# A change to a kernel

A Trainium2 kernel in raw Bass. Each change is traced through the code before it is run; then its result is given, and at the end why.

## The inputs

From the reference program:

~~~python
D_MODEL = 2048
BATCH = 1
SEQ = 128
DEPTH = 1
DEC_BATCH = 1
DEC_SEQ = 512
PAST_LEN = 256
GRID_W = 64
N_HEADS = 16
N_KV_HEADS = 4
HEAD_DIM = 128
Q_GROUP = N_HEADS // N_KV_HEADS
ATTN_WIDTH = N_HEADS * HEAD_DIM
KV_WIDTH = N_KV_HEADS * HEAD_DIM
WINDOW = 128
BLOCK = 128
CONV_WIDTH = D_MODEL // 2
CONV_KERNEL = 31
N_EXPERTS = 16
D_EXPERT = D_MODEL // 2
EC_FACTOR = 2
ROPE_BASE = 10000.0
EPS = 1e-6
N_MOD = 6
NEG = -1e30
SPLITS = (2 * CONV_WIDTH,
          2 * CONV_WIDTH + ATTN_WIDTH,
          2 * CONV_WIDTH + ATTN_WIDTH + KV_WIDTH,
          2 * CONV_WIDTH + ATTN_WIDTH + 2 * KV_WIDTH,
          2 * CONV_WIDTH + ATTN_WIDTH + 2 * KV_WIDTH + D_MODEL)
IN_COLS = 2 * CONV_WIDTH + ATTN_WIDTH + 2 * KV_WIDTH + 2 * D_MODEL
kernel_name = "hybrid_diffusion_conformer_swa_ec_step"
_drawn_inputs = setup_inputs
def setup_inputs(seed: int = 0) -> dict:
    key = jax.random.key(seed)
    ks = jax.random.split(key, 32)
    f32 = jnp.float32
    nrm = lambda k, shp, s: jax.random.normal(k, shp, f32) * s
    D = D_MODEL
    return {
        "x_prompt": nrm(ks[0], (BATCH, SEQ, D), 1.0),
        "x_sample": nrm(ks[1], (DEC_BATCH, DEC_SEQ, D), 1.0),
        "c": nrm(ks[2], (DEC_BATCH, D), 1.0),
        "cache_k": nrm(ks[3], (DEC_BATCH, DEPTH, PAST_LEN, N_KV_HEADS, HEAD_DIM), 1.0),
        "cache_v": nrm(ks[4], (DEC_BATCH, DEPTH, PAST_LEN, N_KV_HEADS, HEAD_DIM), 1.0),
        "c_ctx": nrm(ks[5], (D,), 1.0),
        "w_ada": nrm(ks[6], (DEPTH, D, N_MOD * D), 0.5 * D ** -0.5),
        "b_ada": nrm(ks[7], (DEPTH, N_MOD * D), 0.01),
        "norm1_g": 1.0 + nrm(ks[8], (DEPTH, D), 0.01),
        "w_in": nrm(ks[9], (DEPTH, D, IN_COLS), D ** -0.5),
        "conv_dw": nrm(ks[10], (DEPTH, CONV_KERNEL, CONV_WIDTH), CONV_KERNEL ** -0.5),
        "conv_dw_b": nrm(ks[11], (DEPTH, CONV_WIDTH), 0.01),
        "conv_ln_g": 1.0 + nrm(ks[12], (DEPTH, CONV_WIDTH), 0.01),
        "conv_ln_b": nrm(ks[13], (DEPTH, CONV_WIDTH), 0.01),
        "w_conv_out": nrm(ks[14], (DEPTH, CONV_WIDTH, D), CONV_WIDTH ** -0.5),
        "attn_sink": nrm(ks[15], (DEPTH, N_HEADS), 0.5),
        "w_attn_out": nrm(ks[16], (DEPTH, ATTN_WIDTH, D), ATTN_WIDTH ** -0.5),
        "w_out": nrm(ks[17], (DEPTH, D, D), D ** -0.5),
        "norm2_g": 1.0 + nrm(ks[18], (DEPTH, D), 0.01),
        "w_router": nrm(ks[19], (DEPTH, D, N_EXPERTS), D ** -0.5),
        "b_router": nrm(ks[20], (DEPTH, N_EXPERTS), 0.01),
        "w_exp_gate": nrm(ks[21], (DEPTH, N_EXPERTS, D, D_EXPERT), D ** -0.5),
        "w_exp_up": nrm(ks[22], (DEPTH, N_EXPERTS, D, D_EXPERT), D ** -0.5),
        "w_exp_down": nrm(ks[23], (DEPTH, N_EXPERTS, D_EXPERT, D), D_EXPERT ** -0.5),
        "final_norm_g": 1.0 + nrm(ks[24], (D,), 0.01),
    }
def setup_inputs(seed=0):
    import zlib
    import numpy as np
    out = dict(_drawn_inputs(seed))
    spreads = {}
    factors = {'cache_k': 6.151,
     'cache_v': 5.115,
     'b_ada': 4.327,
     'norm1_g': 5.971,
     'conv_dw_b': 8.0,
     'conv_ln_g': 8.0,
     'conv_ln_b': 8.0,
     'attn_sink': 8.0,
     'norm2_g': 8.0,
     'b_router': 8.0,
     'final_norm_g': 5.661}
    for name, (base, spread) in spreads.items():
        noise = np.random.default_rng([zlib.crc32(name.encode()), seed]).standard_normal(out[name].shape)
        drawn = base * np.exp(spread * noise) if base else spread * noise
        out[name] = __import__('jax').numpy.asarray(drawn.astype(out[name].dtype))
    for name, factor in factors.items():
        out[name] = (out[name] * factor).astype(out[name].dtype)
    return out
~~~

## The kernel

This version passes the check below. Parts that the changes do not touch are left out, as marked.

~~~python
import concourse.bass as bass
from concourse import mybir
from concourse.alu_op_type import AluOpType as ALU
F32 = mybir.dt.float32
F32R = mybir.dt.float32r
U32 = mybir.dt.uint32
ACT = mybir.ActivationFunctionType
AX = mybir.AxisListType.X
ds = bass.ds
D = 2048
KT = D // 128
NL = 512
NC = 128
N = NL + NC
# ... lines 15 to 18 left out
CT = CW // 128
TAPS = 31
PAD = TAPS // 2
NE = 16
FT = (D // 2) // 128
CAPL, CAPC = 2 * NL // NE, 2 * NC // NE
CAP = CAPL + CAPC
# ... lines 26 to 28 left out
HALF = N // 2
ZW = PAD + NL + 2 * PAD + NC + PAD
CO = ZW - 2 * PAD
UNIT = 2048
RAW, SPL = 4, 2
A1, QN, GN, SN, TN, CN, ON = 2 * KT, 24, 16, 32, 16, 8, 16
ADA = 6 * KT
U = 4
US = 8
G_Q = A1 - 2
LAG = 4
G_S = A1 + 2
KH = KT // 2
# ... lines 42 to 47 left out
G_T = G_S + 3 * SN
G_C = G_T + TN
G_O = G_C + CN
G_E = G_O + ON
CREDIT = SPL
CONDW = 62
SLOTS = CAP
PIECES = 2 * KT + 2 * FT
# ... lines 56 to 64 stand in the diff
    return j // 2 + (KT if j % 2 else 0)
def raw_use(first, stride, body, i, k):
    at = first + stride * k
    return at % RAW, at // RAW + i * (body * stride // RAW)
def build(nc, a, out):
    def sem(name):
        return nc.alloc_semaphore(name)
# ... lines 72 to 78 left out
    def at(name, shape, dtype, offset):
        offset = (offset + 31) // 32 * 32
        names[name] = nc.alloc_sbuf_tensor_at(name, shape, dtype, offset=offset)
        size = 4
        for x in shape[1:]:
            size *= x
        assert offset + size <= Z0, (name, offset + size)
        return names[name], offset + size
# ... lines 87 to 104 left out
    ident, o = at("ident", [128, 128], F32, o)
# ... lines 106 to 122 left out
    nrm, _ = at("nrm", [128, 4, 8], F32, o - 2 * N * 4)
# ... lines 124 to 126 left out
    att8, _ = at("att8", [128, 8, N], F32, o)
# ... lines 128 to 156 left out
    t3s, _ = at("t3s", [128, KH, HALF], F32, R0)
    t3lo, o = at("t3lo", [128, KH, HALF], F32R, R0)
    t1hi, o = at("t1hi", [128, KH, HALF], F32R, o)
    t1s, _ = at("t1s", [128, KH, HALF], F32, o)
    t1lo, o = at("t1lo", [128, KH, HALF], F32R, o)
    t2hi, o = at("t2hi", [128, KH, HALF], F32R, o)
    t2s, _ = at("t2s", [128, KH, HALF], F32, o)
# ... lines 164 to 166 left out
    hls, _ = at("hls", [128, KT, N], F32, X0 + KT * N * 4)
# ... lines 168 to 175 left out
    ls1, _ = at("ls1", [128, 672], F32, Y0 + CT * ZW * 4)
    ls2, _ = at("ls2", [128, 672], F32, Y0 + CT * ZW * 4 + 2688)
    ls3, _ = at("ls3", [128, 672], F32, Y0 + CT * ZW * 4 + 2 * 2688)
    lq, _ = at("lq", [128, 2, 672], F32, Y0 + CT * ZW * 4 + 3 * 2688)
    ON0 = Y0 + 2 * CT * N * 4 + (CT * ZW - CT * N) * 4
    gscrow, o = at("gscrow", [128, 2, D], F32, Y0)
# ... lines 182 to 184 left out
    xst, o = at("xst", [128, 2, 5, 128], F32, o)
    zst, o = at("zst", [128, 2, 5, 128], F32, o)
    cprod, _ = at("cprod", [128, 2, NE, KT], F32, o - N * 4)
    wrg, o = at("wrg", [128, 2, KT, NE], F32, o)
# ... lines 189 to 195 stand in the diff
    rstat, o = at("rstat", [128, 4, 5], F32, o)
    assert o <= SMALL - 512, (o, SMALL)
    stage, o = at("stage", [128, 3, 2, KT], F32, ON0 + 6 * N * 4)
    rowsb, o = at("rowsb", [96, 128], F32, o)
    assert o <= ON0 + 2 * D * 4
    lgt, o = at("lgt", [128, 256], F32, Y0)
    lg5, o = at("lg5", [128, 5, NE], F32, o)
    sm5b, o = at("sm5b", [128, 5], F32, o)
    rs16, o = at("rs16", [128, 5, 16], F32, o)
    work, o = at("work", [16, N], F32, o)
# ... lines 206 to 226 stand in the diff
    fst, o = at("fst", [128, 5, 8], F32, o)
    assert o <= R0 + 2 * UNIT * 4
    pu = nc.alloc_psum_tensor("pu", [128, 4, 512], F32)
    ps = nc.alloc_psum_tensor("ps", [128, 2, 512], F32)
    pt = nc.alloc_psum_tensor("pt", [128, 2, 512], F32)
    def dr(name, shape):
        return nc.dram_tensor(name, shape, F32).ap()
    qT_d, kT_d = dr("q_rot", [NH, 128, N]), dr("k_rot", [NKV, 128, N])
    v_d = dr("v_tok", [NKV, 128, 5, HD])
    at_d = dr("att", [NH, 128, N])
    zr_d = dr("glu_rows", [CT, 128, N])
    b12_d = nc.dram_tensor("kept_block", [2, 128, KH, HALF], F32R).ap()
# ... lines 239 to 245 stand in the diff
    hi_ready, lo_ready = sem("hi_ready"), sem("lo_ready")
    dense_mm = sem("dense_mm")
    psum_free = [sem("psum_free0"), sem("psum_free1")]
# ... lines 249 to 251 left out
    slot_loaded = [sem(f"slot_loaded{i}") for i in range(ERING)]
# ... lines 253 to 284 left out
    rows_stored, gscrow_loaded, slots_loaded = sem("rows_stored"), sem("gscrow_loaded"), sem("slots_loaded")
    rt_loaded, wrg_made, cst_sum, cst_mm = sem("rt_loaded"), sem("wrg_made"), sem("cst_sum"), sem("cst_mm")
    post_tr, post_mm, x_turned, z_turned = sem("post_tr"), sem("post_mm"), sem("x_turned"), sem("z_turned")
    acc_stored, z_stored = [sem("acc_stored0"), sem("acc_stored1")], [sem("z_stored0"), sem("z_stored1")]
# ... lines 289 to 297 stand in the diff
    st_mm, sp_hi, sp_lo = sem("st_mm"), sem("sp_hi"), sem("sp_lo")
    s_made, e1_made, combined = sem("s_made"), sem("e1_made"), sem("combined")
    t_made, t_hi, t_lo = sem("t_made"), sem("t_hi"), sem("t_lo")
    kept, zrow_stored, zt_loaded = sem("kept"), [sem("zrow_stored0"), sem("zrow_stored1")], sem("zt_loaded")
    blk_loaded, b12_loaded = slot_loaded[4:8], kept
# ... lines 303 to 307 left out
    def used_slot(n):
        return 16 if n < 4 else 16 * PAIRS if n < 8 else 0
# ... lines 310 to 314 left out
    ON_MM = CREDIT + QN + GN + SN + TN + 2 * CN
# ... lines 316 to 334 left out
    def keys_of(j):
        lo, hi = max(0, j - 1), min(NL // 128, j + 2)
        return lo, hi
    def sync_program(sp):
        def load(src, slot, use, first=False):
            if not first:
                sp.wait_ge(raw_freed[slot], 2 * use)
            sp.dma_start(raw[:, slot, :], src).then_inc(raw_loaded[slot], 16)
        sp.dma_start(cond[:, :, :], a["cond"]).then_inc(cond_loaded, 16)
        for c in range(4):
            sp.dma_start(xin[:, 4 * c:4 * c + 4, :], a["x"][:, 4 * c:4 * c + 4, :]).then_inc(slot_loaded[c], 16)
        for d in range(2):
            sp.dma_start(wfirst[:, d, :], a["w_in"][d]).then_inc(first_loaded[d], 16)
# ... lines 348 to 351 left out
        def load_block(u, b, at_):
            d, h = NKV + 2 * u + b // 2, b % 2
            sp.dma_start(blk[at_], a["w_in"][d][:, KH * 128 * h:KH * 128 * h + KH * 128]).then_inc(blk_loaded[at_], 16)
        sp.wait_ge(h_lo, KT)
        for u in range(PLAIN + 1):
            for n, b in enumerate((0, 2, 1, 3)):
                if u:
                    sp.wait_ge(sp_lo, 4 * (u - 1) + n + 1)
                load_block(u, b, b)
        for v in range(1, FAST):
            sp.wait_ge(sp_lo, product(v - 1, 3) + 1)
            load_block(PLAIN + v, 0, place(v, 0))
            sp.wait_ge(sp_lo, product(v - 1, 4) + 1)
            sp.wait_ge(s_made, 4 * v)
            load_block(PLAIN + v, 2, place(v, 2))
            sp.wait_ge(sp_lo, product(v - 1, 5) + 1)
            load_block(PLAIN + v, 3, 3)
            sp.wait_ge(sp_lo, product(v - 1, 6) + 1)
            load_block(PLAIN + v, 1, place(v, 1))
        sp.wait_ge(st_mm, product(FAST - 1, 2) + 1)
        for i in range(SN // US):
            for k in range(US):
                slot, use = raw_use(G_S, 3, US, i, k)
                load(a["w_in"][i * US + (QN + GN + k)], slot, use)
                for b in range(2):
                    at_ = G_S + 3 * k + 1 + b
                    if i == 0 and k == 0 and b == 1:
                        sp.wait_ge(st_mm, product(FAST - 1, 3) + 1)
                    load(a["w_ada"][i * (2 * US) + (A1 + 2 * k + b)], at_ % RAW, at_ // RAW + i * (3 * US // RAW))
        for name, first, n in (("w_attn_out", G_T, TN), ("w_conv_out", G_C, CN), ("w_out", G_O, ON)):
            with sp.Fori(0, n // U) as i:
                for k in range(U):
                    load(a[name][i * U + k], *raw_use(first, 1, U, i, k))
        def expert_unit(e, j):
            sp.dma_start(ering[:, (j + LEAD) % ERING, :],
                         a["w_experts"][e * EU + j]).then_inc(slot_loaded[(j + LEAD) % ERING], 16)
        for j in range(EU):
            if j < ERING - LEAD:
                sp.wait_ge(raw_freed[j], 2 * ((G_E + RAW - 1 - j) // RAW))
            if j == ERING - LEAD:
                sp.wait_ge(dense_mm, ON_MM + ON)
# ... lines 393 to 407 stand in the diff
        for q in range(5):
            for h in range(2):
                sp.wait_ge(fin_vec, MM_ALL + 2 * q + h + 1)
                sp.wait_ge(fin_act, MM_ALL + 2 * q + h + 1)
                sp.dma_start(out["y"][8 * h:8 * h + 8, :, 128 * q:128 * q + 128].rearrange("k p n -> p k n"),
                             fout[:, q, 8 * h:8 * h + 8, :]).then_inc(fin_stored, 16)
        sp.wait_ge(fin_stored, 16 * 10)
    def pool_program(pool):
        def settle():
            pool.sem_inc(passed, 1)
        pool.memset(ident[:, :], 0.0).then_inc(const_made, 1)
        pool.memset(ones[:, :], 1.0 / D).then_inc(const_made, 1)
# ... lines 420 to 423 left out
        for dst, name in ((bada, "b_ada"), (norms, "norms"), (taps, "taps"), (convp, "convp"),
                          (sinks, "sinks")):
            pool.dma_start(dst[:], a[name]).then_inc(small_loaded, 16)
# ... lines 427 to 434 left out
        def rotate(n, dst, state=None, stored=0):
# ... lines 436 to 444 left out
            pool.dma_start(dst, rbs[:, :]).then_inc(rope_stored, 16)
# ... lines 446 to 449 left out
        for n, src in enumerate((hhi, hlo)):
            pool.dma_start(b12_d[n], src[:, 0:KH, HALF:N]).then_inc(kept, 16)
# ... lines 452 to 539 left out
        pool.dma_start(rows_d[:, :], rowsb[:, :]).then_inc(rows_stored, 16)
        def load_x(t):
            pool.dma_start(xres[:, t % 3, :], a["x"][:, t, :]).then_inc(x_res[t % 3], 16)
        pool.wait_ge(dense_mm, ON_MM)
        for t in range(3):
            load_x(t)
        pool.dma_start(wr[:, :, :], a["w_router"]).then_inc(rt_loaded, 16)
        pool.wait_ge(rows_stored, 16)
        pool.dma_start(gscrow[:, :, :].rearrange("p s n -> p (s n)"),
# ... lines 549 to 558 stand in the diff
            if t + 3 < ON:
                pool.wait_ge(post_mm, t + 1)
# ... lines 561 to 581 stand in the diff
            if e + 1 < NE:
# ... lines 583 to 598 stand in the diff
    RV_RSTD = 7
# ... lines 600 to 606 stand in the diff
            if read is not None:
                pe.wait_ge(mod_ready, read)
            for kt in range(KT):
                g = 32 * (kt % 4)
                last = nc.tensor.matmul(bank[g:g + 32, 0:128], condw[:, kt, 30 - 2 * u:62 - 2 * u],
                                        raw[:, slot, kt * 128:kt * 128 + 128], start=u == 0 and kt < 4,
                                        stop=kt >= KT - 4, skip_group_check=True)
            last.then_inc(raw_freed[slot], 2)
# ... lines 615 to 618 left out
        def dense(d, p, dk, pk, hi, lo, k0, k1, off, kts):
            for kt in range(k0, k1):
                w = off + kt * 128
                for c in range(2):
                    o = pu[:, 2 * pk + c, 0:HALF]
                    cols = slice(c * HALF, c * HALF + HALF)
# ... lines 625 to 628 left out
            if k1 == kts:
                last.then_inc(dense_mm, 1)
# ... lines 631 to 634 left out
        def mean_over_channels(src, dst, width, signal):
# ... lines 636 to 638 left out
            last.then_inc(signal, 1)
        pe.sem_inc(dense_mm, CREDIT)
        pe.sem_inc(att_qk, 10)
        pe.sem_inc(att_pv, 1)
        pe.sem_inc(att_tr, 1)
# ... lines 644 to 690 left out
        def half_product(g, out, form, first):
            right, rest = half(form, True), half(form, False)
            for k in range(KH):
                w = slice(128 * k, 128 * k + 128)
                nc.tensor.matmul(out, bhi[:, g % 3, w], right[:, k, :], start=first and k == 0, stop=False,
                                 skip_group_check=True)
                nc.tensor.matmul(out, bhi[:, g % 3, w], rest[:, k, :], start=False, stop=False, skip_group_check=True)
                last = nc.tensor.matmul(out, blo[:, g % 2, w], right[:, k, :], start=False, stop=k == KH - 1,
                                        skip_group_check=True)
# ... lines 700 to 777 left out
        def pv(i, n):
            h, j = STEPS[n]
            lo, hi = keys_of(j)
# ... lines 781 to 788 left out
        def opening(c, k0, k1):
            for at_ in range(k0, k1):
# ... lines 791 to 793 left out
                w, cols, o = slice(128 * kt, 128 * kt + 128), slice(c * HALF, c * HALF + HALF), pu[:, c, 0:HALF]
# ... lines 795 to 799 left out
        for i in range(SN // US):
            for k in range(US):
# ... lines 802 to 804 left out
                parts = max(2, len(steps))
# ... lines 806 to 816 left out
                for x in range(parts):
# ... lines 818 to 827 left out
                    if x < 2:
                        at_ = G_S + 3 * k + 1 + x
# ... lines 830 to 872 left out
        def post(t):
# ... lines 874 to 886 left out
            for q in range(5):
                g, c = 32 * (q % 4), 128 * (q // 4)
                last = nc.tensor.matmul(pt[g:g + NE, 1, c:c + 128], wrg[:, q // 4, t, :],
                                        xres[:, t % 3, 128 * q:128 * q + 128], start=t == 0 and q < 4, stop=t == ON - 1,
                                        skip_group_check=True)
# ... lines 892 to 899 left out
        pe.wait_ge(res_sum, ON)
# ... lines 901 to 905 left out
        nc.tensor.matmul(pu[:, 0, 0:128], lgt[:, 0:128], ident[:, :], start=True, stop=True, skip_group_check=True)
        last = nc.tensor.matmul(pu[:, 0, 128:160], lgt[:, 128:256], ident[:, 0:32], start=False, stop=True,
                                skip_group_check=True)
        last.then_inc(rt_pe, 1)
        pe.wait_ge(x_turned, ON)
        pe.wait_ge(z_turned, ON)
        pe.wait_ge(rt_vec, RV_AFF)
        for q in range(5):
# ... lines 914 to 924 stand in the diff
                                           ident[0:SLOTS, 0:SLOTS])
# ... lines 926 to 956 stand in the diff
                if j == 16:
                    hid_turn(2 * e + 2, TURNS * e + 5, 1)
                if following and 18 <= j < 22:
                    slots_turn(j - 18, 4 * e + (j - 18 + 5), TURNS * e + (j - 12), j % 2)
# ... lines 961 to 974 left out
    def scalar_program(act):
        def split_hi(slot, use, d, dk):
            act.wait_ge(raw_loaded[slot], 16 * (use + 1))
            act.wait_ge(dense_mm, d_done(d))
            nc.scalar.copy(whi[:, dk, :], raw[:, slot, :]).then_inc(hi_ready, 1)
            act.wait_ge(hi_ready, d + 1)
            act.sem_inc(raw_freed[slot], 1)
        def ada_read_out(slot, use, bank, row):
            act.wait_ge(raw_freed[slot], 2 * use + 2)
            nc.scalar.copy(row, bank[:, 0:128]).then_inc(ada_read, 1)
        for freed in (att_exp, att_pt, att_out):
            act.sem_inc(freed, 1)
        act.wait_ge(const_made, 4)
        act.wait_ge(cond_loaded, 16)
        nc.scalar.activation(condw[:, :, 30:32], cond[:, :, :], ACT.Silu).then_inc(cond_ready, 1)
        for kt in range(KT):
            act.wait_ge(slot_loaded[kt // 4], 16)
# ... lines 992 to 994 left out
        def first_hi(d):
            act.wait_ge(first_loaded[d], 16)
            nc.scalar.copy(whi[:, d, :], wfirst[:, d, :]).then_inc(hi_ready, 1)
# ... lines 998 to 1041 left out
        def sum_hi(v, n):
            g, src = product(v, n), stmp[:, :] if n == 2 else blk[home(v, n)]
# ... lines 1044 to 1129 left out
        def softmax(i, n):
            h, j = STEPS[n]
            lo, hi = keys_of(j)
# ... lines 1133 to 1145 left out
        def turned(i, n):
            h, j = STEPS[n]
            lo, hi = keys_of(j)
# ... lines 1149 to 1160 left out
        def stage_s(i):
            def next_unit(k):
                slot, use, d2 = ahead(i, k, US, G_S, 3, QN + GN, SN, G_T)
                split_hi(slot, use, d2, k % 2)
            for k in range(US):
# ... lines 1166 to 1169 left out
                parts = max(2, len(steps))
                for x in range(parts):
# ... lines 1172 to 1174 left out
                    if k == US - 1 and x == 1:
                        at_ = G_S + 3 * k + 1 + x
# ... lines 1177 to 1211 left out
        def ln_swish():
            act.wait_ge(ln_c, LN_RSTD)
            for m in range(CT):
# ... lines 1215 to 1217 left out
                row = lt2 if m % 2 else lt1
# ... lines 1219 to 1225 left out
                nc.scalar.copy(ahi[:, m, :], row[:, 0:N]).then_inc(ln_hi, 1)
# ... lines 1227 to 1231 left out
        for t in range(TN):
            act.wait_ge(dense_mm, D_T + t + 1 + CREDIT)
# ... lines 1234 to 1240 left out
        for m in range(KT):
            act.wait_ge(mix_sum, m + 1)
            nc.scalar.copy(hhi[:, m, :], (lt2 if m % 2 else lt1)[:, 0:N]).then_inc(mix_hi, 1)
# ... lines 1244 to 1247 left out
        def tokens_out(t):
            act.wait_ge(post_tr, t + 1)
            if t >= 2:
                act.wait_ge(acc_stored[t % 2], 16 * (t // 2))
            nc.scalar.copy(xst[:, t % 2, :, :], flat).then_inc(x_turned, 1)
        for t in range(ON):
# ... lines 1254 to 1259 left out
            finish_split(t, D_T + TN + CN, G_O, None, ON)
        tokens_out(ON - 1)
        act.wait_ge(post_mm, ON)
        act.wait_ge(wrg_made, 2)
        for g, w in ((0, 256), (64, 128)):
            last = nc.scalar.copy(lgt[g:g + NE, 0:w], pt[g:g + NE, 1, 0:w])
        last.then_inc(lgt_made, 1)
        act.wait_ge(rt_vec, 2)
# ... lines 1268 to 1302 stand in the diff
            nc.scalar.activation(fst[:, 2, q0:q1], fst[:, 4, q0:q1], ACT.Sqrt).then_inc(fin_root, 1)
        with act.Fori(0, NE - 1) as e:
            expert(e, True)
        expert(NE - 1, False)
        nc.scalar.activation(fst[:, 4, 7:8], ones[:, 0:1], ACT.Sqrt)
        for h in range(2):
            for q in range(5):
                act.wait_ge(slot_loaded[5 * h + q], 32 * NE + 16 + used_slot(5 * h + q))
# ... lines 1311 to 1337 left out
    def vector_program(vec):
# ... lines 1339 to 1343 left out
        def split_lo(slot, use, d, dk):
            vec.wait_ge(hi_ready, d + 1)
            nc.vector.tensor_tensor(wlo[:, dk, :], raw[:, slot, :], whi[:, dk, :].bitcast(F32),
                                    ALU.subtract).then_inc(lo_ready, 1)
# ... lines 1348 to 1370 left out
        c2 = "p (c n) -> p c n"
# ... lines 1372 to 1414 left out
        def form_sum(form, k, terms):
            dst, n = made(form, k), len(terms)
            in0 = terms[0]
            for x, (op, in1) in enumerate(terms[1:]):
                ins = nc.vector.tensor_tensor(dst, in0, in1, op)
# ... lines 1420 to 1712 left out
        for r, src in enumerate((mod[:, 3 * KT:4 * KT, :], gsc[:, :, :], mod[:, 5 * KT:6 * KT, :])):
# ... lines 1714 to 1760 left out
        def ln_low():
            for m in range(CT):
                vec.wait_ge(ln_hi, m + 1)
                row = lt2 if m % 2 else lt1
# ... lines 1765 to 1787 left out
        for m in range(KT):
# ... lines 1789 to 1793 left out
            row = (lt2 if m % 2 else lt1)[:, 0:N]
# ... lines 1795 to 1810 left out
        def tokens_z(t):
# ... lines 1812 to 1816 left out
            cols = slice(128 * t, 128 * t + 128)
# ... lines 1818 to 1861 left out
        vec.wait_ge(post_mm, ON)
# ... lines 1863 to 1867 left out
        rv = [0]
        def rt(ins):
            rv[0] += 1
            ins.then_inc(rt_vec, 1)
            vec.wait_ge(rt_vec, rv[0])
# ... lines 1873 to 1884 left out
        vec.wait_ge(rt_pe, 1)
# ... lines 1886 to 1896 left out
        vec.wait_ge(rt_pe, 2)
        for src, w0, w1, s0, cap in ((ps[0:16, 0, :], 0, NL, 0, CAPL), (ps[0:16, 1, 0:NC], NL, N, CAPL, CAPC)):
            for r in range(cap // 8):
                s8 = slice(s0 + 8 * r, s0 + 8 * r + 8)
                rt(nc.vector.max(vals[:, s8], src))
                rt(nc.vector.max_index(idxu[:, s8], vals[:, s8], src))
                if r + 1 < cap // 8:
                    rt(nc.vector.match_replace(work[:, w0:w1], vals[:, s8], src, -1.0))
                src = work[:, w0:w1]
        rt(nc.vector.tensor_copy(idxf[:, 0:CAPL], idxu[:, 0:CAPL]))
# ... lines 1907 to 1926 stand in the diff
            nc.vector.scalar_tensor_tensor(out=xe[:, cols], in0=xe[:, cols], scalar=xe[:, D:D + 1], in1=shslot[:, cols],
# ... lines 1928 to 1968 stand in the diff
        fc = [0]
        def fc_link(ins):
            fc[0] += 1
# ... lines 1972 to 2000 left out
    with nc.Block() as block:
        @block.sync
        def _(sp):
            sync_program(sp)
        @block.gpsimd
        def _(pool):
            pool_program(pool)
        @block.tensor
        def _(pe):
            tensor_program(pe)
        @block.scalar
        def _(act):
            scalar_program(act)
        @block.vector
        def _(vec):
            vector_program(vec)
def laid_out(x):
# ... lines 2018 to 2027 left out
    tok = np.concatenate([w["x_sample"][0], w["x_prompt"][0]], axis=0)
# ... lines 2029 to 2038 left out
    order = [*range(v0, v0 + NKV), *range(k0, k0 + NKV), *range(q0, q0 + NH)]
# ... lines 2040 to 2047 left out
    o["cache_v"] = f(w["cache_v"][0, 0].reshape(2, 128, NKV, HD).transpose(2, 1, 0, 3))
# ... lines 2049 to 2051 left out
    o["w_router"] = f(w["w_router"][0].reshape(KT, 128, NE).transpose(1, 0, 2))
    o["b_router"] = f(w["b_router"][0].reshape(NE, 1))
    def columns(w, m):
        k, n = w.shape
# ... lines 2056 to 2063 stand in the diff
    o["w_experts"] = f(np.concatenate(ew))
    own = np.zeros((128, 2), np.float32)
    own[:CAP, 0] = 1
    own[128 - CAP:, 1] = 1
    o["own"] = own
    quarter = HD // 4
    inv = 10000.0 ** (-np.arange(quarter, dtype=np.float32) / np.float32(quarter))
    t = np.arange(NL)
# ... lines 2072 to 2105 left out
~~~

## The check

Each version is built for the chip and then run in the instruction-level simulator with its race detector on. The run must end, and the outputs must be finite and agree with the reference within bounds. A version can fail by a data race, a semaphore race, a deadlock, NaN or inf, wrong values, a read of memory that it has not written, or a refusal by the build. The simulator fills memory that was never written with NaN and refuses most reads of bytes that still belong to an earlier tile.

## Change 1, to the kernel above

~~~diff
--- before.py
+++ after.py
@@ -56,9 +56,9 @@
 EU = PIECES // 2
 ERING = 12
 LEAD = ERING - 2
-AHEAD = 3
 ROW = D + 16
 TURNS = 6
+WIDE = CAPL + 32
 def ada_use(j):
     return raw_use(j, 0, 1, 0, 0)
 def ada_of(j):
@@ -189,7 +189,8 @@
     wr, o = at("wr", [128, KT, NE], F32, o)
     assert o <= ON0, (o, ON0)
     shslot, o = at("shslot", [SLOTS, D], F32, ON0)
-    g2slot, o = at("g2slot", [SLOTS, D], F32, o)
+    g2l, o = at("g2l", [128, 2, 512], F32, o)
+    g2c, o = at("g2c", [128, 2, 256], F32, o)
     cst, o = at("cst", [128, 5, NE], F32, o)
     brow, o = at("brow", [128, NE], F32, o)
     csum, o = at("csum", [128, 2, NE], F32, o)
@@ -206,21 +207,22 @@
     vals, o = at("vals", [16, SLOTS], F32, o)
     idxu, o = at("idxu", [16, SLOTS], U32, o)
     idxf, o = at("idxf", [16, SLOTS], F32, o)
-    gate_all, o = at("gate_all", [SLOTS, NE], F32, o)
+    gate2, o = at("gate2", [128, 2, NE], F32, o)
+    idx2, o = at("idx2", [128, 2, NE], U32, o)
+    vdup, o = at("vdup", [16, 2, 128], F32, o)
+    idup, o = at("idup", [16, 2, 128], F32, o)
     idx_all, o = at("idx_all", [SLOTS, NE], U32, o)
     xe, o = at("xe", [SLOTS, ROW], F32, o)
-    ysl, o = at("ysl", [SLOTS, D], F32, o)
-    hid, o = at("hid", [SLOTS, 512], F32, o)
-    xhi, o = at("xhi", [128, KT, SLOTS], F32R, o)
-    xlo, o = at("xlo", [128, KT, SLOTS], F32R, o)
-    fsq, _ = at("fsq", [128, 2, 1024], F32, o - 2 * KT * SLOTS * 4)
-    hthi, o = at("hthi", [128, FT, SLOTS], F32R, o)
-    htlo, o = at("htlo", [128, FT, SLOTS], F32R, o)
+    yl, o = at("yl", [128, 2, 512], F32, o)
+    yc, o = at("yc", [128, 2, 256], F32, o)
+    hidl, o = at("hidl", [128, 256], F32, o)
+    hidc, o = at("hidc", [128, 128], F32, o)
+    fsq, _ = at("fsq", [128, 2, 1024], F32, o)
+    xt, o = at("xt", [128, KT, WIDE], F32, o)
+    ht, o = at("ht", [128, 2, 384], F32, o)
     assert o <= ON0, (o, ON0)
     ering, o = at("ering", [128, ERING, UNIT], F32, X0)
     assert o == R0 + 2 * UNIT * 4
-    ehi, o = at("ehi", [128, AHEAD, UNIT], F32R, o)
-    elo, o = at("elo", [128, AHEAD, UNIT], F32R, o)
     assert o <= Y0, (o, Y0)
     fin, o = at("fin", [128, 5, D], F32, X0)
     fout, o = at("fout", [128, 5, KT, 128], F32, o)
@@ -239,7 +241,8 @@
     th_d = dr("gates_tanh", [2 * KT, 128, N])
     mx_d = dr("mixed_a", [KT, 128, N])
     rows_d = dr("mod_rows", [96, 128])
-    acc_d = dr("tokens_acc", [N, D])
+    acc_d = dr("tokens_acc", [N + 16, D])
+    acc_l, acc_c = (acc_d.rearrange("n (t x) -> (n t) x", t=t) for t in (4, 8))
     z_d = dr("tokens_z", [N, ROW])
     raw_loaded = [sem(f"raw_loaded{i}") for i in range(RAW)]
     raw_freed = [sem(f"raw_freed{i}") for i in range(RAW)]
@@ -289,9 +292,9 @@
     sq_mm, rstd_stored = sem("sq_mm"), sem("rstd_stored")
     lgt_made = sem("lgt_made")
     rt_pe, rt_vec, rt_act = sem("rt_pe"), sem("rt_vec"), sem("rt_act")
-    ex_hi, ex_lo, ex_mm = sem("ex_hi"), sem("ex_lo"), sem("ex_mm")
+    ex_mm = sem("ex_mm")
     xe_loaded, xe_made = sem("xe_loaded"), sem("xe_made")
-    psu_mm, psu_hi, psu_lo = sem("psu_mm"), sem("psu_hi"), sem("psu_lo")
+    psu_mm, psu_copied = sem("psu_mm"), sem("psu_copied")
     hid_silu, hid_done = sem("hid_silu"), sem("hid_done")
     y_made, y_free, y_added = sem("y_made"), sem("y_free"), sem("y_added")
     y_last = [sem("y_last0"), sem("y_last1")]
@@ -393,15 +396,15 @@
             if j == ERING:
                 sp.wait_ge(xe_loaded, 16)
             if j >= ERING:
-                sp.wait_ge(ex_lo, j - ERING + 1)
+                sp.wait_ge(ex_mm, j - ERING + 1)
             expert_unit(0, j)
         with sp.Fori(1, NE) as e:
             for j in range(EU):
-                sp.wait_ge(ex_lo, e * EU + (j - ERING + 1))
+                sp.wait_ge(ex_mm, e * EU + (j - ERING + 1))
                 expert_unit(e, j)
-        sp.wait_ge(ex_lo, NE * EU - 5)
+        sp.wait_ge(ex_mm, NE * EU - 5)
         for h in range(2):
-            sp.wait_ge(y_last[h], 16)
+            sp.wait_ge(y_last[h], 32)
             cols = slice(1024 * h, 1024 * h + 1024)
             for q in range(5):
                 sp.dma_start(fin[:, q, cols], acc_d[128 * q:128 * q + 128, cols]).then_inc(slot_loaded[5 * h + q], 16)
@@ -549,10 +552,14 @@
                        rows_d[32:64, :].rearrange("a c -> (a c)").partition_broadcast(128)).then_inc(gscrow_loaded, 16)
         pool.wait_ge(mix_lo, KT)
         pool.dma_start(brow[:, :], a["b_router"].rearrange("e o -> (e o)").partition_broadcast(128)).then_inc(rt_loaded, 16)
-        for dst, first in ((shslot, 0), (g2slot, 64)):
-            for s, p0, p1 in ((0, 0, CAPL), (1, CAPL, SLOTS)):
-                row = rows_d[first + 16 * s:first + 16 * s + 16, :].rearrange("a c -> (a c)")
-                pool.dma_start(dst[p0:p1, :], row.partition_broadcast(p1 - p0)).then_inc(slots_loaded, 16)
+        for s, p0, p1 in ((0, 0, CAPL), (1, CAPL, SLOTS)):
+            row = rows_d[16 * s:16 * s + 16, :].rearrange("a c -> (a c)")
+            pool.dma_start(shslot[p0:p1, :], row.partition_broadcast(p1 - p0)).then_inc(slots_loaded, 16)
+        for s, dst, n, wide in ((0, g2l, 2, 64), (1, g2c, 4, 32)):
+            for t in range(n):
+                for h in range(2):
+                    row = rows_d[64 + 16 * s:80 + 16 * s, :].rearrange("a c -> (a c)")[1024 * (n * h + t) // n:1024 * (n * h + t + 1) // n]
+                    pool.dma_start(dst[wide * t:wide * t + wide, h, :], row.partition_broadcast(wide)).then_inc(slots_loaded, 16)
         tok = "(t p) c -> p t c"
         for t in range(ON):
             cols = slice(128 * t, 128 * t + 128)
@@ -561,21 +568,24 @@
                 pool.wait_ge(res_sq, t + 1)
                 load_x(t + 3)
             pool.wait_ge(x_turned, t + 1)
-            pool.dma_start(acc_d[:, cols].rearrange(tok, p=128), xst[:, t % 2, :, :]).then_inc(acc_stored[t % 2], 16)
+            pool.dma_start(acc_d[0:N, cols].rearrange(tok, p=128), xst[:, t % 2, :, :]).then_inc(acc_stored[t % 2], 16)
             pool.wait_ge(z_turned, t + 1)
             pool.dma_start(z_d[:, cols].rearrange(tok, p=128), zst[:, t % 2, :, :]).then_inc(z_stored[t % 2], 16)
+        pool.wait_ge(slots_loaded, 16 * 14)
+        pool.dma_start(acc_d[N:N + 16, :], shslot[0:16, :]).then_inc(rstd_stored, 16)
         pool.wait_ge(rt_vec, RV_RSTD)
         pool.dma_start(z_d[:, D:ROW].rearrange(tok, p=128), rs16[:, :, :]).then_inc(rstd_stored, 16)
         def gather(e):
             pool.indirect_dma_start(xe[:, :], None, z_d[:, :],
                                     bass.IndirectOffsetOnAxis(ap=idx_all[:, e:e + 1], axis=0)).then_inc(xe_loaded, 16)
-        def scatter(e):
-            pool.indirect_dma_start(acc_d[:, :], bass.IndirectOffsetOnAxis(ap=idx_all[:, e:e + 1], axis=0), ysl[:, :],
-                                    None, compute_op=ALU.add).then_inc(y_added, 16)
+        def scatter(e, h, signal):
+            for dst, c, src in ((acc_l, 0, yl), (acc_c, 1, yc)):
+                pool.indirect_dma_start(dst[:, :], bass.IndirectOffsetOnAxis(ap=idx2[:, c, e:e + 1], axis=0), src[:, h, :],
+                                        None, element_offset=1024 * h, compute_op=ALU.add).then_inc(signal, 16)
         for b in range(2):
             pool.wait_ge(z_stored[b], 16 * (ON // 2))
             pool.wait_ge(acc_stored[b], 16 * (ON // 2))
-        pool.wait_ge(rstd_stored, 16)
+        pool.wait_ge(rstd_stored, 32)
         pool.wait_ge(rt_vec, RV_END)
         gather(0)
         for e in range(NE):
@@ -583,16 +593,15 @@
                 pool.wait_ge(psu_mm, 4 + TURNS * e)
                 gather(e + 1)
             if e:
-                pool.wait_ge(y_added, 16 * e)
+                pool.wait_ge(y_added, 64 * e)
             pool.sem_inc(y_free, 1)
             if e + 1 < NE:
-                pool.wait_ge(y_made, 2 * e + 4)
-                scatter(e)
+                for h in range(2):
+                    pool.wait_ge(y_made, 2 * e + 3 + h)
+                    scatter(e, h, y_added)
         for h in range(2):
             pool.wait_ge(y_made, 2 * NE + 1 + h)
-            pool.indirect_dma_start(acc_d[:, :], bass.IndirectOffsetOnAxis(ap=idx_all[:, NE - 1:NE], axis=0),
-                                    ysl[:, 1024 * h:1024 * h + 1024], None, element_offset=1024 * h,
-                                    compute_op=ALU.add).then_inc(y_last[h], 16)
+            scatter(NE - 1, h, y_last[h])
         pool.wait_ge(vx_stored, 16 * NKV)
         pool.wait_ge(rope_stored, 16 * (2 * NKV + NH))
     FIN = ((0, 1), (1, 5))
@@ -600,7 +609,8 @@
     RV_LOGITS = 11
     RV_AFF = 14
     RV_TOP = RV_AFF + 3 * (CAPL // 8) - 1 + 3 * (CAPC // 8) - 1 + 2
-    RV_END = RV_TOP + 2
+    RV_END = RV_TOP + 1
+    RV_DUP = RV_END + 13
     def tensor_program(pe):
         def ada_unit(slot, use, u, bank, read=None):
             pe.wait_ge(raw_loaded[slot], 16 * (use + 1))
@@ -914,11 +924,16 @@
             last = nc.tensor.transpose(ps[0:16, q // 4, 128 * (q % 4):128 * (q % 4) + 128], lg5[:, q, :], ident[:, :])
         last.then_inc(rt_pe, 1)
         pe.wait_ge(rt_vec, RV_TOP)
-        nc.tensor.transpose(pt[0:SLOTS, 0, 0:NE], vals[:, :], ident[0:16, 0:16])
         nc.tensor.transpose(pt[0:SLOTS, 0, NE:2 * NE], idxf[:, :], ident[0:16, 0:16]).then_inc(rt_pe, 1)
+        pe.wait_ge(rt_vec, RV_DUP)
+        for n, src in enumerate((vdup, idup)):
+            for c in range(2):
+                at_ = 64 + NE * (2 * n + c)
+                last = nc.tensor.transpose(pt[:, 0, at_:at_ + NE], src[:, c, :], ident[0:16, 0:16])
+        last.then_inc(rt_pe, 1)
         def slots_turn(g, made, turn, bank):
             pe.wait_ge(xe_made, made)
-            pe.wait_ge(psu_lo, turn + 1)
+            pe.wait_ge(psu_copied, turn + 1)
             for k in range(4):
                 c = 128 * (4 * g + k)
                 last = nc.tensor.transpose(ps[:, bank, SLOTS * k:SLOTS * k + SLOTS], xe[:, c:c + 128],
@@ -926,31 +941,38 @@
             last.then_inc(psu_mm, 1)
         def hid_turn(made, turn, bank):
             pe.wait_ge(hid_done, made)
-            pe.wait_ge(psu_lo, turn + 1)
-            for k in range(4):
-                last = nc.tensor.transpose(ps[:, bank, SLOTS * k:SLOTS * k + SLOTS], hid[:, 128 * k:128 * k + 128],
-                                           ident[0:SLOTS, 0:SLOTS])
+            pe.wait_ge(psu_copied, turn + 1)
+            for k in range(2):
+                nc.tensor.transpose(ps[:, bank, 128 * k:128 * k + 128], hidl[:, 128 * k:128 * k + 128], ident[:, :])
+            last = nc.tensor.transpose(ps[:, bank, 256:384], hidc[:, :], ident[:, :])
             last.then_inc(psu_mm, 1)
         def expert(e, following):
             for j in range(EU):
                 if j in (0, 8):
                     pe.wait_ge(y_made, 2 * e + (j // 8 + 1))
                 if j in (0, 2, 4, 6):
-                    pe.wait_ge(psu_lo, TURNS * e + (3 + j // 2))
+                    pe.wait_ge(psu_copied, TURNS * e + (3 + j // 2))
                 if j in (16, 18):
-                    pe.wait_ge(psu_lo, TURNS * e + (7 + (j - 16) // 2))
-                pe.wait_ge(ex_lo, e * EU + (j + 1))
+                    pe.wait_ge(psu_copied, TURNS * e + (7 + (j - 16) // 2))
+                slot = (j + LEAD) % ERING
+                pe.wait_ge(slot_loaded[slot], 32 * e + (16 * (j // ERING + 1) + used_slot(slot)))
                 h = j // 8 if j < 16 else 2 + (j - 16) // 4
                 kts = KT if h < 2 else FT
-                for b in range(2):
-                    k = 2 * (j % 8 if h < 2 else j % 4) + b
-                    hi, lo = (xhi[:, k, :], xlo[:, k, :]) if h < 2 else (hthi[:, k, :], htlo[:, k, :])
-                    for left, ring in ((hi, ehi), (hi, elo), (lo, ehi)):
-                        for c in range(2):
-                            w = 1024 * b + 512 * c
-                            last = nc.tensor.matmul(pu[0:SLOTS, 2 * (h % 2) + c, :], left, ring[:, j % AHEAD, w:w + 512],
-                                                    start=k == 0 and left is hi and ring is ehi,
-                                                    stop=k == kts - 1 and left is lo)
+                for c, parts, wide in ((0, 2, 512), (1, 4, 256)):
+                    for b in range(2):
+                        k = 2 * (j % 8 if h < 2 else j % 4) + b
+                        q = k % 4
+                        if h < 2:
+                            left = xt[:, k, CAPL:WIDE] if c else xt[:, k, 0:CAPL]
+                        elif c:
+                            left = ht[:, k // 4, 256 + 32 * q:288 + 32 * q]
+                        else:
+                            left = ht[:, k // 4, 128 * (q % 2) + 64 * (q // 2):128 * (q % 2) + 64 * (q // 2) + 64]
+                        for t in range(parts):
+                            g, w = 128 // parts, 1024 * b + wide * t
+                            last = nc.tensor.matmul(pu[g * t:g * t + g, 2 * c + h % 2, 0:wide], left,
+                                                    ering[:, slot, w:w + wide], start=k == 0, stop=k == kts - 1,
+                                                    skip_group_check=True)
                 last.then_inc(ex_mm, 1)
                 if j == 9:
                     hid_turn(2 * e + 1, TURNS * e + 4, 0)
@@ -1268,35 +1290,27 @@
         nc.scalar.activation(rstat[:, 0, :], rstat[:, 1, :], ACT.Sqrt).then_inc(rt_act, 1)
         act.wait_ge(rt_vec, RV_LOGITS)
         nc.scalar.activation(lg5[:, :, :], lg5[:, :, :], ACT.Exp).then_inc(rt_act, 1)
-        def unit_hi(e, j):
-            slot = (j + LEAD) % ERING
-            act.wait_ge(slot_loaded[slot], 32 * e + (16 * (j // ERING + 1) + used_slot(slot)))
-            nc.scalar.copy(ehi[:, j % AHEAD, :], ering[:, slot, :]).then_inc(ex_hi, 1)
-        def turned_hi(dst, turn, bank):
+        def slots_copy(g, turn, bank):
             act.wait_ge(psu_mm, turn + 1)
-            nc.scalar.copy(dst, ps[:, bank, 0:4 * SLOTS].rearrange("p (k s) -> p k s", k=4)).then_inc(psu_hi, 1)
+            nc.scalar.copy(xt[:, 4 * g:4 * g + 4, 0:SLOTS],
+                           ps[:, bank, 0:4 * SLOTS].rearrange("p (k s) -> p k s", k=4)).then_inc(psu_copied, 1)
+        def hid_copy(h, turn, bank):
+            act.wait_ge(psu_mm, turn + 1)
+            nc.scalar.copy(ht[:, h, :], ps[:, bank, 0:384]).then_inc(psu_copied, 1)
         def silu(e, h):
             act.wait_ge(ex_mm, e * EU + 8 * (h + 1))
-            nc.scalar.activation(hid[:, :], pu[0:SLOTS, 2 * h, :], ACT.Silu).then_inc(hid_silu, 1)
-        act.wait_ge(dense_mm, ON_MM + ON)
-        for j in range(AHEAD):
-            unit_hi(0, j)
+            nc.scalar.activation(hidl[:, :].rearrange("p (q f) -> p q f", q=2),
+                                 pu[:, h, :].rearrange("p (q s f) -> p q s f", q=2, s=2)[:, :, 0, :], ACT.Silu)
+            nc.scalar.activation(hidc[:, :], pu[:, 2 + h, 0:128], ACT.Silu).then_inc(hid_silu, 1)
         for g in range(4):
-            turned_hi(xhi[:, 4 * g:4 * g + 4, :], g, g % 2)
+            slots_copy(g, g, g % 2)
         def expert(e, following):
-            for j in range(EU):
-                if j in (7, 15):
-                    silu(e, j // 8)
-                if j == 16:
-                    turned_hi(hthi[:, 4:8, :], TURNS * e + 5, 1)
-                if following or j + AHEAD < EU:
-                    act.wait_ge(ex_mm, e * EU + (j + 1))
-                    unit_hi(e, j + AHEAD)
-                if j == 10:
-                    turned_hi(hthi[:, 0:4, :], TURNS * e + 4, 0)
-                if following and 18 <= j < 22:
-                    g = j - 18
-                    turned_hi(xhi[:, 4 * g:4 * g + 4, :], TURNS * e + (6 + g), g % 2)
+            for h in range(2):
+                silu(e, h)
+                hid_copy(h, TURNS * e + 4 + h, h)
+            if following:
+                for g in range(4):
+                    slots_copy(g, TURNS * e + 6 + g, g % 2)
         def tile_root(g):
             act.wait_ge(fin_c, 5 * FAST + 7 * g + 3)
             q0, q1 = FIN[g]
@@ -1907,20 +1921,9 @@
         rt(nc.vector.tensor_scalar(idxf[:, CAPL:SLOTS], idxu[:, CAPL:SLOTS], float(NL), None, ALU.add))
         assert rv[0] == RV_TOP, (rv, RV_TOP)
         vec.wait_ge(rt_pe, 3)
-        rt(nc.vector.tensor_copy(gate_all[:, :], pt[0:SLOTS, 0, 0:NE]))
         rt(nc.vector.tensor_copy(idx_all[:, :], pt[0:SLOTS, 0, NE:2 * NE]))
         assert rv[0] == RV_END, (rv, RV_END)
-        vec.sem_inc(psu_lo, 2)
         vec.sem_inc(y_made, 2)
-        def unit_lo(e, j):
-            vec.wait_ge(ex_hi, e * EU + (j + 1))
-            slot = (j + LEAD) % ERING
-            nc.vector.tensor_tensor(elo[:, j % AHEAD, :], ering[:, slot, :], ehi[:, j % AHEAD, :].bitcast(F32),
-                                    ALU.subtract).then_inc(ex_lo, 1)
-        def turned_lo(dst, hi, turn, bank):
-            vec.wait_ge(psu_hi, turn + 1)
-            nc.vector.tensor_tensor(dst, ps[:, bank, 0:4 * SLOTS].rearrange("p (k s) -> p k s", k=4), hi.bitcast(F32),
-                                    ALU.subtract).then_inc(psu_lo, 1)
         def modulate(e, g):
             vec.wait_ge(xe_loaded, 16 * (e + 1) if isinstance(e, int) else e * 16 + 16)
             cols = slice(512 * g, 512 * g + 512)
@@ -1928,41 +1931,55 @@
                                            op0=ALU.mult, op1=ALU.add).then_inc(xe_made, 1)
         def gated(e, h):
             vec.wait_ge(hid_silu, 2 * e + (h + 1))
-            gate = gate_all[:, e:e + 1] if isinstance(e, int) else gate_all[:, ds(e, 1)]
-            nc.vector.scalar_tensor_tensor(out=hid[:, :], in0=pu[0:SLOTS, 2 * h + 1, :], scalar=gate, in1=hid[:, :],
-                                           op0=ALU.mult, op1=ALU.mult).then_inc(hid_done, 1)
+            last = None
+            for c, dst, up in ((0, hidl[:, :].rearrange("p (q f) -> p q f", q=2),
+                                pu[:, h, :].rearrange("p (q s f) -> p q s f", q=2, s=2)[:, :, 1, :]),
+                               (1, hidc[:, :], pu[:, 2 + h, 128:256])):
+                gate = gate2[:, c, e:e + 1] if isinstance(e, int) else gate2[:, c, ds(e, 1)]
+                last = nc.vector.scalar_tensor_tensor(out=dst, in0=up, scalar=gate, in1=dst, op0=ALU.mult, op1=ALU.mult)
+            last.then_inc(hid_done, 1)
         def slots_y(e, h):
             vec.wait_ge(ex_mm, e * EU + (20 + 4 * h))
             if h == 0:
                 vec.wait_ge(y_free, e + 1)
-            cols = slice(1024 * h, 1024 * h + 1024)
-            nc.vector.tensor_tensor(ysl[:, cols].rearrange(c2, c=2), pu[0:SLOTS, 2 * h:2 * h + 2, :],
-                                    g2slot[:, cols].rearrange(c2, c=2), ALU.mult).then_inc(y_made, 1)
-        vec.wait_ge(slots_loaded, 64)
-        for j in range(2):
-            unit_lo(0, j)
+            nc.vector.tensor_tensor(yl[:, h, :], pu[:, h, :], g2l[:, h, :], ALU.mult)
+            nc.vector.tensor_tensor(yc[:, h, :], pu[:, 2 + h, 0:256], g2c[:, h, :], ALU.mult).then_inc(y_made, 1)
+        vec.wait_ge(slots_loaded, 16 * 14)
+        for b in range(2):
+            vec.wait_ge(acc_stored[b], 16 * (ON // 2))
+            vec.wait_ge(z_stored[b], 16 * (ON // 2))
+        nc.vector.memset(xt[:, :, SLOTS:WIDE], 0.0).then_inc(psu_copied, 2)
+        rt(nc.vector.memset(vdup[:, 1, :], 0.0))
+        pads = idup[:, 1, :].rearrange("p (q s) -> p q s", q=4)
+        for s in range(15):
+            nc.vector.memset(pads[:, :, CAPC + s:CAPC + s + 1], 8.0 * N + s)
+        rt(nc.vector.memset(pads[:, :, 31:32], 8.0 * N + 15))
+        for q in range(1, 4):
+            pad = idup[:, 1, 32 * q + CAPC:32 * q + 32]
+            rt(nc.vector.tensor_scalar(pad, pad, 1.0, 16.0 * q, ALU.mult, ALU.add))
+        rt(nc.vector.tensor_copy(vdup[:, 0, :].rearrange("p (t s) -> p t s", t=2),
+                                 vals[:, 0:CAPL].unsqueeze(1).to_broadcast([16, 2, CAPL])))
+        rt(nc.vector.tensor_copy(vdup[:, 1, :].rearrange("p (q s) -> p q s", q=4)[:, :, 0:CAPC],
+                                 vals[:, CAPL:SLOTS].unsqueeze(1).to_broadcast([16, 4, CAPC])))
+        for t in range(2):
+            rt(nc.vector.tensor_scalar(idup[:, 0, 64 * t:64 * t + 64], idxf[:, 0:CAPL], 4.0, float(t), ALU.mult, ALU.add))
+        for q in range(4):
+            rt(nc.vector.tensor_scalar(idup[:, 1, 32 * q:32 * q + CAPC], idxf[:, CAPL:SLOTS], 8.0, float(q), ALU.mult,
+                                       ALU.add))
+        assert rv[0] == RV_DUP, (rv, RV_DUP)
+        vec.wait_ge(rt_pe, 4)
+        rt(nc.vector.tensor_copy(gate2[:, :, :], pt[:, 0, 64:64 + 2 * NE].rearrange("p (c e) -> p c e", c=2)))
+        rt(nc.vector.tensor_copy(idx2[:, :, :], pt[:, 0, 64 + 2 * NE:64 + 4 * NE].rearrange("p (c e) -> p c e", c=2)))
         for g in range(4):
             modulate(0, g)
-        for g in range(4):
-            turned_lo(xlo[:, 4 * g:4 * g + 4, :], xhi[:, 4 * g:4 * g + 4, :], g, g % 2)
-        unit_lo(0, 2)
         def expert(e, following):
-            for j in range(EU):
-                if j in (7, 15):
-                    gated(e, j // 8)
-                if j == 16:
-                    turned_lo(htlo[:, 4:8, :], hthi[:, 4:8, :], TURNS * e + 5, 1)
-                if following or j + AHEAD < EU:
-                    unit_lo(e, j + AHEAD)
-                if j == 10:
-                    turned_lo(htlo[:, 0:4, :], hthi[:, 0:4, :], TURNS * e + 4, 0)
-                if following and 11 <= j < 15:
-                    modulate(e + 1, j - 11)
-                if following and 18 <= j < 22:
-                    g = j - 18
-                    turned_lo(xlo[:, 4 * g:4 * g + 4, :], xhi[:, 4 * g:4 * g + 4, :], TURNS * e + (6 + g), g % 2)
-                if j in (19, 23):
-                    slots_y(e, (j - 19) // 4)
+            gated(e, 0)
+            if following:
+                for g in range(4):
+                    modulate(e + 1, g)
+            gated(e, 1)
+            for h in range(2):
+                slots_y(e, h)
         with vec.Fori(0, NE - 1) as e:
             expert(e, True)
         expert(NE - 1, False)
@@ -2056,8 +2073,8 @@
         return w.reshape(k // 128, 128, n // m, m).transpose(2, 0, 1, 3)
     ew = []
     for e in range(NE):
-        g, u = columns(w["w_exp_gate"][0, e], 512), columns(w["w_exp_up"][0, e], 512)
-        both = np.concatenate([g, u], axis=3).reshape(2 * KT, 128, 1024)
+        g, u = columns(w["w_exp_gate"][0, e], 128), columns(w["w_exp_up"][0, e], 128)
+        both = np.concatenate([g, u], axis=3).reshape(2, 4, KT, 128, 256).transpose(0, 2, 3, 1, 4).reshape(2 * KT, 128, 1024)
         down = columns(w["w_exp_down"][0, e], 1024).reshape(2 * FT, 128, 1024)
         v = np.concatenate([both, down])
         ew.append(v.reshape(PIECES // 2, 2, 128, 1024).transpose(0, 2, 1, 3).reshape(PIECES // 2, 128, UNIT))
~~~

### Trace

1. The hunks in order.
   - Constants: `AHEAD` goes, and `WIDE = CAPL + 32` = 96 comes in (CAPL 64, CAPC 16, SLOTS 80, EU 24).
   - SBUF: `g2slot` becomes `g2l`/`g2c`. `gate2`, `idx2`, `vdup`, `idup`, `yl`, `yc`, `hidl`, `hidc`, `xt`, `ht` replace the older buffers. `fsq` moves, and `ehi`/`elo` go.
   - DRAM: `acc_d` gains 16 rows, with views `acc_l` (512-wide rows) and `acc_c` (256-wide rows).
   - Semaphores: SP's `ex_lo` waits become `ex_mm`, and `psu_copied` replaces `psu_hi`/`psu_lo`.
   - Pool: 14 slot loads, a pad-row store, and scatters split by half and token class.
   - Counts: `RV_END` is one less, and `RV_DUP` is new.
   - PE: four new transposes, and fp32 products packed by partition group into `pu`.
   - ACT and DVE: the split work is removed, and copy, silu, gate and pad code is rewritten.
   - Host: expert gate/up columns are interleaved in blocks of 128.

2. Does the host layout match the products? Half h and piece k now hold four blocks `[gate128 | up128]`. Latents use t=0,1 with width 512, so partitions 64t+slot of bank h hold blocks 2t and 2t+1. Context uses t=0..3 with width 256, so partitions 32t+slot of bank 2+h hold block t. The silu and gate views `(q s f)` select s=0 and s=1. `hid_turn` puts block 2t+k at column 128k+64t, and the down product reads `128 * (q % 2) + 64 * (q // 2)`. For q=3 that is 192 on both sides. Context reads 256+32q. The layouts match.

3. Could the group starts erase one another? Each t starts with `start=k == 0` on its own partitions: quadrants 0-1 and 2-3 for latents, one quadrant each for context. The Trainium skill's PSUM page says that a first matmul clears bits over the bank times the quadrants it writes. The groups are therefore independent, and each output stays inside one bank.

4. PSUM reuse. Expert 1 at j=0 needs `y_made` 3, which is the initial 2 plus `slots_y(0,0)`; at j=8 it needs 4. Unit 16 overwrites banks 0 and 2 after the `hid_done` wait at j=9. Unit 20 overwrites banks 1 and 3 after the wait at j=16. For the last expert the same expressions give 31 and 32. Ordered.

5. `psu_copied`: the memset gives 2, four slot copies give 6, and the hidden copies give 7 and 8. Expert 0 waits 3..6, then 7 at j=16 and 8 at j=18. Expert 1 waits 9..12, which the next four copies reach. A turn waits turn+1, so the copy two turns back has finished. ACT's own first increment follows a PE turn that waited on the memset, so that handover is ordered too.

6. Removed waits. The ring is now read by PE directly: it waits `slot_loaded` itself, and SP waits `ex_mm` at e*24+j-11, the unit that last used the slot. `hidl` is overwritten by `silu(e,1)` only after `hid_copy(e,0)`, which waits for the transposes. `xt` is overwritten only after a `psu_mm` raised behind unit 18, later than its last reader, unit 15.

7. Routing counts. The added `rt` calls are 1 + 1 + 3 + 2 + 2 + 4 = 13, which matches `RV_DUP`. The fifteen unsignalled pad memsets precede a signalled one on the strict-FIFO VectorE queue, and the readers follow its wait. Transposes write columns 64..127 of `pt` bank 0, and `gate2` and `idx2` read 64..95 and 96..127. `rt_pe` reaches 4. Every byte of `vdup` and `idup` is written first.

8. Slot loads: 2 + 4 + 8 = 14, and both waits use 224. `g2l` takes columns 1024h+512t and `g2c` takes 1024h+256t, matching indices 4*token+t and 8*token+q with offset 1024h. `rstd_stored` is awaited only at 32. Four scatters per expert give 64 in `y_added`, and each `y_last` reaches 32 by two.

9. Are the pad indices in bounds and unique? They run 5120+16q+s, that is 5120..5183, while `acc_c` has 656*8 = 5248 rows. Half 1 adds four rows and ends at 5187. Each list is unique. Across the two halves, however, half 0 touches rows 5120..5183 and half 1 touches 5124..5187. Real tokens use only q below 4 and stay disjoint, but the pads overlap on 60 rows. `scatter(e, 0, ...)` and `scatter(e, 1, ...)` have only a `y_made` wait between them, with no wait on the first scatter's completion. The skill's DMA page says accumulating DMAs on the same bytes need the earlier semaphore, the same queue not being enough. The pad gate is 0, so zero is added and values are unharmed, but two unordered read-modify-writes hit the same DRAM bytes.

10. Space and aliases from Y0. `idxf` ends near 5216 bytes, the routing buffers end near 7584, and `xe` ends near 15840. `yl` and `yc` take it to about 21984, and the hidden rows to about 23520. `fsq` starts there and takes 2*1024*4 = 8192 bytes. `xt` starts at the same offset and takes 16*96*4 = 6144. `ht` follows directly. So `fsq[:, 1, 512:1024]` lies on the first 2048 bytes of `ht`: all of `ht[:, 0, :]` (1536 bytes) and part of `ht[:, 1, :]`. Formerly `fsq` fitted inside the 10240 bytes of `xhi`/`xlo`.

11. Can `fsq` be written while `ht` is read? The last expert's units 20..23 read all of `ht` for output half 1. `slots_y(NE - 1, 0)` needs only unit 19, then the scatter raises `y_last[0]`, SP loads `fin` for h=0, and ACT's final loop waits `slot_loaded[5 * h + q]`. That chain carries no wait for units 20..23. The lines that select the `fsq` row are left out. If row 1 is used during h=0, its write races PE's reads of `ht`; if the row is chosen by h, `y_last[1]` closes it.

12. Remaining places. `cst`, `brow`, `csum` and `rstat` move 2048 bytes down, to ON0+14336..14928, below `stage` at 15360. `brow` waits `mix_lo`, and the first writers of the others are left out. The `xt` memset waits both store pairs over the old staging rows. `fin` covers ring slots 0..4, whose last reader is unit 18, and SP waits `NE * EU - 5`.

13. Weighing. Arithmetic, counts and PSUM grouping close. Two unordered accesses remain: the pad-row overlap of the two half scatters, present in every expert from the first, and `fsq` over `ht` at the end, which depends on an unseen row choice. The first needs a detector that resolves indirect addresses. Neither points to a hang or certain wrong values, so a data race is the likeliest failure.

Verdict before the run: it fails with a data race (chance of passing: 32 in 100).

### Result

The version failed with a data race.

~~~text
RaceCondition: Single-core race (core 0)
READ(tokens_acc) without proper synchronization with prior op WRITE(tokens_acc) that updates y_added to 32, but this READ only waited on y_added >= 0. Both are SDMA packets (numbered per (queue, engine) ring, over the whole run, in the order their producers registered them): prior is packet #421 on SWDGE queue 0 (qPoolDynamic) engine 5; current is packet #423 on SWDGE queue 0 (qPoolDynamic) engine 4: different SDMA engines of one queue, and nothing but a waited semaphore orders packets across engines. Remedy: wait the earlier DMA's semaphore before issuing the later one, or keep every packet o [cut]
Prior Instruction I-1878 :  PL DMACopy out=[dt.float32@tokens_acc_set:[[256, 5248], [1, 256]]] in=[dt.float32@yc_164_set:[[512, 128], [1, 256]], dt.uint32@idx2_158_set+16:[[32, 128], [1, 1]], R[Pool_last_index_1876]] queue=qPoolDynamic mode=Copy oob_is_err=True cce_op=AluOpType.add single_packet=False ant_dge_precooked=False  update:S[y_added]+=16
Current Instruction I-1885 :  PL DMACopy out=[dt.float32@tokens_acc_set:[[256, 5248], [1, 256]]] in=[dt.float32@yc_164_set+256:[[512, 128], [1, 256]], dt.uint32@idx2_158_set+16:[[32, 128], [1, 1]], R[Pool_last_index_1883]] queue=qPoolDynamic mode=Copy oob_is_err=True cce_op=AluOpType.add single_packet=False ant_dge_precooked=False  update:S[y_added]+=16
~~~

## Trying a fix

Step 9 found it: prior I-1878 and current I-1885 scatter `yc` halves 0 and 1, unordered, onto shared pad rows. Pads need 8*(N+s)+q, the token form, keeping the halves concurrent. Step 11's `fsq` likely overlaps live `ht` too, so it moves behind.

~~~diff
--- before.py
+++ after.py
@@ -218,7 +218,7 @@
     hidl, o = at("hidl", [128, 256], F32, o)
     hidc, o = at("hidc", [128, 128], F32, o)
-    fsq, _ = at("fsq", [128, 2, 1024], F32, o)
     xt, o = at("xt", [128, KT, WIDE], F32, o)
     ht, o = at("ht", [128, 2, 384], F32, o)
+    fsq, o = at("fsq", [128, 2, 1024], F32, o)
     assert o <= ON0, (o, ON0)
     ering, o = at("ering", [128, ERING, UNIT], F32, X0)
@@ -1953,9 +1953,9 @@
         pads = idup[:, 1, :].rearrange("p (q s) -> p q s", q=4)
         for s in range(15):
-            nc.vector.memset(pads[:, :, CAPC + s:CAPC + s + 1], 8.0 * N + s)
-        rt(nc.vector.memset(pads[:, :, 31:32], 8.0 * N + 15))
+            nc.vector.memset(pads[:, :, CAPC + s:CAPC + s + 1], 8.0 * (N + s))
+        rt(nc.vector.memset(pads[:, :, 31:32], 8.0 * (N + 15)))
         for q in range(1, 4):
             pad = idup[:, 1, 32 * q + CAPC:32 * q + 32]
-            rt(nc.vector.tensor_scalar(pad, pad, 1.0, 16.0 * q, ALU.mult, ALU.add))
+            rt(nc.vector.tensor_scalar(pad, pad, 1.0, float(q), ALU.mult, ALU.add))
         rt(nc.vector.tensor_copy(vdup[:, 0, :].rearrange("p (t s) -> p t s", t=2),
                                  vals[:, 0:CAPL].unsqueeze(1).to_broadcast([16, 2, CAPL])))
~~~

Half 0 now uses row residues 0..3 modulo 8 and half 1 residues 4..7, so pads never meet; the 64 indices stay unique, and half 1 ends at row 5247 of 5248. Signal counts are unchanged. `fsq` ends at Y0+40928, below ON0 at Y0+42880, on bytes whose early users appear finished. The remaining risk is a hidden race at a left-out line or in the final stage. Chance of passing: 80 in 100.

The patched version passed the check.

By the index arithmetic the two halves now touch disjoint rows, and the run passes with no wait added between them; the patched version was not run on a chip. This cures the fault and gives up no overlap. Moving `fsq` is proven neither needed nor sufficient, since no run tested it alone. The alias with `ht` was certain by the byte sum; that `ht` was still live rested on a guess at left-out lines.

## Why change 1 failed

The Trainium skill's DMA page decides the case: an accumulate reads its destination and writes it later with nothing holding the bytes in between, and the same queue or issuing engine does not order a later DMA's read after an earlier DMA's write: wait for the earlier DMA's semaphore. Before the change each expert but the last had one scatter, awaited through `y_added`. The last expert's two halves wrote disjoint columns of 80 token rows, with no pads.

From this race a chip's outputs would not suffer: the pad addends are zero, and the final loads read only rows below N.

The trace in hindsight. Step 9 decided it, with the right rows, overlap, missing wait and zero addends.

Steps 10 and 11 named a second hazard, `fsq` over `ht`. The byte sum is right (`fsq` from 23520 to 31712, `ht` from 29664). Whether it would have raced rests on left-out lines and stays open: the first run stopped earlier, and the patched version gives `fsq` its own bytes. Step 12 left the first writers of `cst`, `csum` and `rstat` unseen; the passing run reports nothing there.

The runs settle what step 13 left open, whether the detector resolves indirect addresses. The message prints the whole of `acc_c` for both scatters, yet the patched version, whose halves name disjoint rows, passes with no wait on the first scatter's completion between them.

To carry over. When an accumulating indirect scatter is split by `element_offset`, work out the destination bytes that each part touches, from its full index set with padding included and from the offset. The two sets must be disjoint, unless the first part is known complete, as by a wait on its semaphore, before the second part is issued.
